# A change to a kernel

A Trainium2 kernel in Tile for eight cores. Each change is traced through the code before it is run; then its result is given, and at the end why.

## The inputs

From the reference program:

~~~python
D_MODEL = 1024
BATCH = 1
SEQ = 512
DEPTH = 2
N_META = 16
HG_HEADS = 8
HG_KDIM = 128
HG_VDIM = 128
HG_WIDTH = HG_HEADS * HG_VDIM
HG_QK_WIDTH = HG_HEADS * HG_KDIM
CHUNK = 16
AT_HEADS = 8
AT_HEAD_DIM = 64
AT_WIDTH = AT_HEADS * 2 * AT_HEAD_DIM
MIX_WIDTH = HG_WIDTH + AT_WIDTH
Q_BLOCK = 128
ROPE_THETA = 10000.0
NORM_EPS = 1e-6
F_FLOOR = 1e-30
IN_COLS = (HG_QK_WIDTH, HG_QK_WIDTH, HG_QK_WIDTH, HG_WIDTH, HG_WIDTH,
           AT_WIDTH, AT_WIDTH, AT_WIDTH, AT_WIDTH)
IN_WIDTH = 9216
kernel_name = "hymba_hgrn2_diffattn_encoder"
_drawn_inputs = setup_float32
def setup_float32(seed: int = 0) -> dict:
    key = jax.random.key(0)
    ks = jax.random.split(key, 10)
    f32 = jnp.float32
    return {
        "x": jax.random.normal(ks[0], (BATCH, SEQ, D_MODEL), f32),
        "meta_tokens": jax.random.normal(ks[1], (N_META, D_MODEL), f32),
        "norm_g": 1.0 + 0.02 * jax.random.normal(ks[2], (DEPTH, D_MODEL), f32),
        "w_in": jax.random.normal(ks[3], (DEPTH, D_MODEL, IN_WIDTH), f32) * D_MODEL ** -0.5,
        "hg_lb_logits": jax.random.normal(ks[4], (DEPTH, 2, HG_QK_WIDTH), f32),
        "hg_norm_g": 1.0 + 0.02 * jax.random.normal(ks[5], (DEPTH, HG_VDIM), f32),
        "diff_lambda": 0.1 * jax.random.normal(ks[6], (DEPTH, 4, AT_HEAD_DIM), f32),
        "diff_subln_g": 1.0 + 0.02 * jax.random.normal(ks[7], (DEPTH, 2 * AT_HEAD_DIM), f32),
        "w_out": jax.random.normal(ks[8], (DEPTH, MIX_WIDTH, D_MODEL), f32) * MIX_WIDTH ** -0.5,
        "final_norm_g": 1.0 + 0.02 * jax.random.normal(ks[9], (D_MODEL,), f32),
    }
def setup_float32(seed=0):
    import zlib
    import numpy as np
    out = dict(_drawn_inputs(seed))
    spreads = {}
    factors = {'hg_norm_g': 4.737, 'diff_subln_g': 6.23, 'final_norm_g': 2.855}
    for name, (base, spread) in spreads.items():
        noise = np.random.default_rng([zlib.crc32(name.encode()), seed]).standard_normal(out[name].shape)
        drawn = base * np.exp(spread * noise) if base else spread * noise
        out[name] = jnp.asarray(drawn.astype(out[name].dtype))
    for name, factor in factors.items():
        out[name] = (out[name] * factor).astype(out[name].dtype)
    return out
def setup_inputs():
    return {k: jnp.asarray(v).astype(jnp.bfloat16) for k, v in setup_float32(0).items()}
~~~

## The kernel

This version passes the check below.

~~~python
import math
import numpy as np
import ml_dtypes
from concourse import mybir
import concourse.bass as bass
from concourse.kernels.custom_comms import mesh
BF = mybir.dt.bfloat16
F32 = mybir.dt.float32
U8 = mybir.dt.uint8
I32 = mybir.dt.int32
ALU = mybir.AluOpType
ACTF = mybir.ActivationFunctionType
AX = mybir.AxisListType
GRP = [list(range(8))]
T = 528
NX = 512
PADT = 544
EPS = 1e-6
SLOTS = (1, 2, 0, 5, 6, 3, 7, 4, 8)
QT = [(j * 128, 128) for j in range(4)] + [(512, 16)]
LV = (1, 2, 4, 8, 16)
def input_shard_spec():
    return {}
def _tables():
    pos = np.concatenate([np.arange(16, 528), np.arange(16)]).astype(np.float32)
    inv = (10000.0 ** (-np.arange(0, 64, 2, dtype=np.float32) / 64)).astype(np.float32)
    ang = pos[None, :] * inv[:, None]
    c = np.tile(np.cos(ang), (4, 1)).astype(np.float32)
    s = np.tile(np.sin(ang), (4, 1)).astype(np.float32)
    cs = np.stack([c, s], axis=1)
    rot = np.zeros((128, 128), np.float32)
    for b in (0, 64):
        for i in range(32):
            rot[b + 32 + i, b + i] = -1.0
            rot[b + i, b + 32 + i] = 1.0
    ident = np.eye(128, dtype=np.float32)
    m4 = (np.arange(128)[:, None] % 32 == np.arange(128)[None, :] % 32).astype(np.float32)
    mats = np.stack([ident, rot, m4], axis=1).astype(ml_dtypes.bfloat16)
    masks = np.zeros((128, 6, 2, 160), np.uint8)
    s_ = np.arange(128)[:, None] % 32
    t_ = np.arange(160)[None, :] % 32
    for i, n in enumerate(LV):
        same = (s_ // (2 * n)) == (t_ // (2 * n))
        f = same & ((s_ // n) % 2 == 0) & ((t_ // n) % 2 == 1)
        b = same & ((s_ // n) % 2 == 1) & ((t_ // n) % 2 == 0)
        masks[:, i, 0] = f
        masks[:, i, 1] = b
    masks[:, 5, 0] = s_ == t_
    return cs, mats, masks
def kernel(tc, ins, outs):
    nc = tc.nc
    cs_np, mats_np, masks_np = _tables()
    cs_d = nc.inline_tensor(cs_np, name="cs_tab")
    mats_d = nc.inline_tensor(mats_np, name="mats_tab")
    masks_d = nc.inline_tensor(masks_np, name="masks_tab")
    pid = nc.sync.partition_id()
    from contextlib import ExitStack
    with ExitStack() as es:
        P = es.enter_context(tc.sbuf_pool(name="per", bufs=1))
        W2 = es.enter_context(tc.sbuf_pool(name="wk", bufs=2))
        PO = es.enter_context(tc.psum_pool(name="po", bufs=1))
        pp = {}
        PH = es.enter_context(tc.psum_pool(name="ph", bufs=1))
        PB = es.enter_context(tc.psum_pool(name="pb", bufs=2))
        def psum_phase(kind, tag):
            if pp:
                pp["es"].close()
            pe = pp["es"] = ExitStack()
            pa = pp["b"] = pe.enter_context(tc.psum_pool(name=f"p{kind}{tag}", bufs=2 if kind == "w" else 4))
            pp["ring"] = [PB, PB, PH] if kind == "w" else [PB] * 2 + [pa] * 4 + [PH]
            pp["i"] = 0
        es.callback(lambda: pp["es"].close())
        psum_phase("s", "i")
        def sm(shape=(128, 512), dt=F32):
            pool = pp["ring"][pp["i"] % len(pp["ring"])]
            pp["i"] += 1
            return pool.tile(list(shape), dt, name="sm")
        def sm_h():
            return PH.tile([128, 512], F32, name="sm")
        def lasting_only():
            pp["ring"] = [PB, PB, PH]
        def acc1():
            return PO.tile([128, 512], F32, name="o")
        dma = nc.sync.dma_start
        dma2 = nc.scalar.dma_start
        def log_tables():
            nc.scalar.preload_act_table_set("natural_log_exp_and_others")
        def tanh_tables():
            nc.scalar.preload_act_table_set("exp_and_others")
        es.enter_context(tc.manual_schedule(engines={mybir.EngineType.PE, mybir.EngineType.Activation}))
        log_tables()
        xn = P.tile([128, 4, 1024], BF, name="xn")
        xm = P.tile([16, 1024], BF, name="xm")
        mats = P.tile([128, 3, 128], BF, name="mats")
        vecs = P.tile([20, 128], BF, name="vecs")
        lbv = P.tile([4, 128], BF, name="lbv")
        xr = ins["x"][0].rearrange("(j p) d -> j p d", p=128)
        for j in range(4):
            dma(out=xn[:, j, :], in_=xr[j])
        dma2(out=mats[:], in_=mats_d[:, :, :])
        dma2(out=vecs[0:16, :], in_=ins["norm_g"][:, :].rearrange("l (k p) -> (l k) p", p=128))
        dma2(out=vecs[16:18, :], in_=ins["hg_norm_g"][:, :])
        dma2(out=vecs[18:20, :], in_=ins["diff_subln_g"][:, :])
        W = [[None] * 6 for _ in range(2)]
        masks = P.tile([128, 6, 2, 160], U8, name="masks")
        cst = P.tile([128, 2, T], F32, name="cst")
        def load_w(l):
            src = ins["w_in"][l].rearrange("(k p) c -> p k c", p=128)
            for g in range(5):
                w = P.tile([128, 8, 128], BF, name=f"w{l}_{g}")
                dma(out=w[:], in_=src[:, :, bass.ds(pid * 128 + SLOTS[g] * 1024, 128)])
                W[l][g] = w
                if l == 0 and g == 0:
                    dma(out=lbv[:], in_=ins["hg_lb_logits"][:, :, :].rearrange("l r c -> (l r) c")[:, bass.ds(pid * 128, 128)])
                    dma(out=xm[:], in_=ins["meta_tokens"][:, :])
                if l == 0 and g == 2:
                    dma(out=masks[:], in_=masks_d[:, :, :, :])
                if l == 0 and g == 3:
                    dma(out=cst[:], in_=cs_d[:, :, :])
            w = P.tile([128, 8, 4, 128], BF, name=f"w{l}_n")
            for g in range(4):
                dma(out=w[:, :, g, :], in_=src[:, :, bass.ds(pid * 128 + SLOTS[5 + g] * 1024, 128)])
            W[l][5] = w
        load_w(0)
        lamv = P.tile([128, 2, 4, 64], BF, name="lamv")
        dma(out=lamv[:].rearrange("p a b c -> p (a b c)"),
            in_=ins["diff_lambda"][:, :, :].rearrange("a b c -> (a b c)").unsqueeze(0).to_broadcast([128, 512]))
        xom = P.tile([16, 128], BF, name="xom")
        dma(out=xom[:], in_=ins["meta_tokens"][:, bass.ds(pid * 128, 128)])
        res0 = P.tile([128, 2, 256], BF, name="res0")
        for c in range(2):
            for g in range(4):
                dma(out=res0[32 * g:32 * g + 32, c, :], in_=ins["x"][0][bass.ds(pid * 32 + 256 * c, 32), 256 * g:256 * g + 256])
        wo = [None, None]
        def load_wo(l, gate=None):
            wo[l] = P.tile([128, 16, 1024], BF, name=f"wo{l}")
            src = ins["w_out"][l].rearrange("(k p) c -> p k c", p=128)
            for q in range(4):
                if gate is not None:
                    nc.gpsimd.tensor_copy(wo[l][0:1, 4 * q, 0:1], gate)
                dma(out=wo[l][:, 4 * q:4 * q + 4, :], in_=src[:, 4 * q:4 * q + 4, :])
        wo0c = P.tile([128, 16, 128], BF, name="wo0c")
        dma(out=wo0c[:], in_=ins["w_out"][0].rearrange("(k p) c -> p k c", p=128)[:, :, bass.ds(pid * 128, 128)])
        load_wo(0)
        load_w(1)
        gt = []
        for nm_, v in (("g1t", ins["norm_g"][1]), ("fgt", ins["final_norm_g"])):
            t = P.tile([128, 256], BF, name=nm_)
            for g in range(4):
                dma(out=t[32 * g:32 * g + 32, :], in_=v[256 * g:256 * g + 256].unsqueeze(0).to_broadcast([32, 256]))
            gt.append(t)
        ident = mats[:, 0, :]
        rot = mats[:, 1, :]
        halft = P.tile([128, 1], F32, name="half")
        nc.vector.memset(halft[:], 0.5)
        epst = P.tile([128, 1], F32, name="epst")
        nc.vector.memset(epst[:], EPS)
        def rsqrt(ss, nrow, ncol, denom, tag):
            y = P.tile([128, ncol], F32, name=f"ry{tag}")
            y = y[0:nrow, :]
            nc.scalar.activation(y, ss, ACTF.Ln, scale=1.0 / denom, bias=epst[0:nrow, :])
            nc.scalar.activation(y, y, ACTF.Exp, scale=-0.5)
            return y
        def newton_rsqrt(ss, nrow, ncol, denom, tag):
            v = P.tile([128, ncol], F32, name=f"nv{tag}")
            y = P.tile([128, ncol], F32, name=f"ny{tag}")
            a = P.tile([128, ncol], F32, name=f"na{tag}")
            it = P.tile([128, ncol], I32, name=f"ni{tag}")
            v, y, a, it = v[0:nrow, :], y[0:nrow, :], a[0:nrow, :], it[0:nrow, :]
            nc.vector.tensor_scalar(v, ss, 1.0 / denom, EPS, op0=ALU.mult, op1=ALU.add)
            nc.vector.tensor_scalar(it, v.bitcast(I32), 1, None, op0=ALU.logical_shift_right)
            nc.vector.tensor_scalar(y.bitcast(I32), it, -1, 0x5F3759DF, op0=ALU.mult, op1=ALU.add)
            for _ in range(2):
                nc.vector.scalar_tensor_tensor(a, y, -0.5, y, op0=ALU.mult, op1=ALU.mult)
                nc.vector.tensor_tensor(a, a, v, op=ALU.mult)
                nc.vector.scalar_tensor_tensor(y, a, 1.5, y, op0=ALU.add, op1=ALU.mult)
            return y
        zz = P.tile([128, 512], BF, name="zz")
        nc.gpsimd.memset(zz[:], 0.0)
        def fill(ps, n, cols=256):
            for _ in range(n):
                nc.tensor.matmul(ps[:, 0:cols], zz[:, 0:128], zz[:, 0:cols], start=True, stop=True)
        def warm(n, cols=512):
            fill(sm(), n, cols)
        warm(13)
        uxs = [None, None]
        def new_ux(c):
            return P.tile([128, 8, 256], BF, name=f"ux{c}")
        def new_um():
            return P.tile([128, 8, 16], BF, name="um")
        vt = P.tile([128, 20], F32, name="vt")
        vt_ps = sm((128, 1024), BF)
        nc.tensor.transpose(vt_ps[:, 0:20], vecs[:], ident[0:20, 0:20])
        nc.vector.tensor_copy(vt[:], vt_ps[:, 0:20])
        ssx = P.tile([128, 4], F32, name="ssx")
        Dx = P.tile([128, 4, 128], BF, name="Dx")
        rxs = [None, None]
        def xsq(j):
            jk = W2.tile([128, 1024], BF, name="jkx")
            if j != 1:
                nc.scalar.activation(jk[:], xn[:, j, :], ACTF.Square, accum_out=ssx[:, j:j + 1])
            else:
                nc.vector.scalar_tensor_tensor(jk[:], xn[:, j, :], 1.0, xn[:, j, :], op0=ALU.mult, op1=ALU.mult, accum_out=ssx[:, j:j + 1])
        def xrs(c):
            rx = rsqrt(ssx[:, 2 * c:2 * c + 2], 128, 2, 1024.0, f"x{c}")
            for j in (2 * c, 2 * c + 1):
                nc.vector.tensor_scalar(Dx[:, j, :], ident, rx[:, j % 2:j % 2 + 1], None, op0=ALU.mult)
        def xtr(c):
            uxs[c] = new_ux(c)
            for j in (2 * c, 2 * c + 1):
                sl = slice(128 * (j % 2), 128 * (j % 2) + 128)
                for h in range(2):
                    ps = sm()
                    for k in range(4):
                        nc.tensor.matmul(ps[:, 128 * k:128 * k + 128], xn[:, j, (4 * h + k) * 128:(4 * h + k) * 128 + 128], Dx[:, j, :], start=True, stop=True)
                    nv = 4 if h == 0 else 2
                    nc.vector.tensor_tensor(uxs[c][:, 4 * h:4 * h + nv, sl], ps[:, 0:128 * nv].rearrange("p (k t) -> p k t", k=nv),
                                            vt[:, 4 * h:4 * h + nv].unsqueeze(2).to_broadcast([128, nv, 128]), op=ALU.mult)
                    for k in range(nv, 4):
                        nc.scalar.activation(uxs[c][:, 4 * h + k, sl], ps[:, 128 * k:128 * k + 128], ACTF.Copy, scale=vt[:, 4 * h + k:4 * h + k + 1])
        xsq(0)
        xsq(1)
        xsq(2)
        xrs(0)
        xsq(3)
        xrs(1)
        xtr(0)
        tanh_tables()
        warm(2)
        xtr(1)
        jk = W2.tile([128, 1024], BF, name="jkx")
        ssm0 = P.tile([16, 1], F32, name="ssm0")
        nc.vector.scalar_tensor_tensor(jk[0:16, :], xm[:], 1.0, xm[:], op0=ALU.mult, op1=ALU.mult, accum_out=ssm0[:])
        rxm = newton_rsqrt(ssm0[:], 16, 1, 1024.0, "xm")
        Dm = P.tile([16, 16], BF, name="Dm")
        nc.vector.tensor_scalar(Dm[:], ident[0:16, 0:16], rxm, None, op0=ALU.mult)
        def meta_u(src, D, l):
            um_ = new_um()
            mps = sm()
            for k in range(8):
                nc.tensor.matmul(mps[:, 16 * k:16 * k + 16], src[:, k * 128:k * 128 + 128], D[:], start=True, stop=True)
            nc.vector.tensor_tensor(um_[:], mps[:, 0:128].rearrange("p (k t) -> p k t", k=8),
                                    vt[:, 8 * l:8 * l + 8].unsqueeze(2).to_broadcast([128, 8, 16]), op=ALU.mult)
            return um_
        lbd = P.tile([128, 2], F32, name="lbd")
        av = P.tile([128, 3, 2], F32, name="av")
        lam_init = [0.8 - 0.6 * math.exp(-0.3 * l) for l in range(2)]
        gains = P.tile([128, 2, 2], F32, name="gains")
        for l in range(2):
            nc.gpsimd.tensor_scalar(gains[:, l, 0:1], vt[:, 16 + l:17 + l], 0.5, None, op0=ALU.mult)
            nc.gpsimd.tensor_scalar(gains[:, l, 1:2], vt[:, 18 + l:19 + l], 0.5 * (1.0 - lam_init[l]), None, op0=ALU.mult)
        nlam = P.tile([128, 2], F32, name="nlam")
        ldot = P.tile([128, 4], F32, name="ldot")
        lprod = P.tile([128, 64], F32, name="lprod")
        lexp = P.tile([128, 2, 2], F32, name="lexp")
        m4f = P.tile([128, 128], F32, name="m4f")
        identf = P.tile([128, 128], F32, name="identf")
        h1 = P.tile([128, 2, 256], F32, name="h1")
        def late_setup():
            lb_ps = sm((128, 1024), BF)
            nc.tensor.transpose(lb_ps[:, 0:4], lbv[:], ident[0:4, 0:4])
            lbt = P.tile([128, 4], F32, name="lbt")
            nc.vector.tensor_copy(lbt[:], lb_ps[:, 0:4])
            nc.gpsimd.tensor_tensor(lbd[:], lbt[:, 2:4], lbt[:, 0:2], op=ALU.subtract)
            nc.scalar.activation(lbd[:], lbd[:], ACTF.Tanh, scale=0.5)
            nc.gpsimd.tensor_scalar(av[:, 0, :], lbd[:], -0.25, 0.25, op0=ALU.mult, op1=ALU.add)
            nc.gpsimd.tensor_scalar(av[:, 1, :], av[:, 0, :], -1.0, 1.0, op0=ALU.mult, op1=ALU.add)
            nc.gpsimd.tensor_scalar(av[:, 2, :], av[:, 0, :], -1.0, None, op0=ALU.mult)
            nc.gpsimd.tensor_copy(m4f[:], mats[:, 2, :])
            nc.gpsimd.tensor_copy(identf[:], ident)
            for l in range(2):
                for i in range(2):
                    nc.vector.scalar_tensor_tensor(lprod[:], lamv[:, l, 2 * i, :], 1.0, lamv[:, l, 2 * i + 1, :],
                                                   op0=ALU.mult, op1=ALU.mult, accum_out=ldot[:, 2 * l + i:2 * l + i + 1])
            nc.scalar.activation(lexp[:].rearrange("p a b -> p (a b)"), ldot[:], ACTF.Exp)
            nc.gpsimd.tensor_tensor(nlam[:], lexp[:, :, 1], lexp[:, :, 0], op=ALU.subtract)
            for l in range(2):
                nc.gpsimd.tensor_scalar(nlam[:, l:l + 1], nlam[:, l:l + 1], lam_init[l], None, op0=ALU.subtract)
        XP = P.tile([128, 2, PADT], BF, name="XP")
        XS = P.tile([128, 2, PADT], BF, name="XS")
        q0 = P.tile([128, PADT], BF, name="q0")
        for x in (XP, XS):
            nc.gpsimd.memset(x[:, :, T:PADT], 0.0)
        nc.gpsimd.memset(q0[:, T:PADT], 0.0)
        KF, QG = XS[:, 0, :], XS[:, 1, :]
        QF, KG = XP[:, 0, :], XP[:, 1, :]
        qks = {g: P.tile([128, PADT], BF, name=f"qr{g}") for g in (3, 4)}
        nc.gpsimd.memset(qks[3][:, T:PADT], 0.0)
        sos = [P.tile([128, 2, 5], F32, name=f"so{l}") for l in range(2)]
        for so_ in sos:
            nc.gpsimd.memset(so_[:], 1.0)
        SEG = ((0, 256), (256, T))
        SC = ((0, 1), (2, 3, 4))
        def cstart(c, g):
            return 128 * c + 32 * g if c < 4 else 512
        def layer(l, uxs, um):
            nq = 5 if l == 0 else 4
            def projT(g, s):
                ps = sm()
                for k in range(8):
                    nc.tensor.matmul(ps[:, 0:256], W[l][g][:, k, :], uxs[s][:, k, :], start=(k == 0), stop=(k == 7))
                if s == 1:
                    for k in range(8):
                        nc.tensor.matmul(ps[:, 256:272], W[l][g][:, k, :], um[0][:, k, :], start=(k == 0), stop=(k == 7))
                return ps
            Tt = P.tile([128, 2, T], F32, name="T1_")
            kdst = (XS[:, 0, :], XP[:, 1, :])
            def hg_gate(d, s):
                a0, a1 = SEG[s]
                n = a1 - a0
                ps = projT(d, s)
                th = W2.tile([128, 272], F32, name="th")
                nc.scalar.activation(th[:, 0:n], ps[:, 0:n], ACTF.Tanh, scale=0.5)
                if l == 0:
                    a, b, na = 0.5, 0.5, -0.5
                else:
                    a, b, na = (av[:, i, d:d + 1] for i in range(3))
                nc.scalar.activation(Tt[:, d, a0:a1], th[:, 0:n], ACTF.Identity, scale=a, bias=halft[:] if l == 0 else b)
                nc.vector.tensor_scalar(Tt[:, d, a0:a1], Tt[:, d, a0:a1], 1e-30, None, op0=ALU.max)
                nc.scalar.activation(kdst[d][:, a0:a1], th[:, 0:n], ACTF.Identity, scale=na, bias=halft[:] if l == 0 else a)
            def hg_q(s):
                a0, a1 = SEG[s]
                ps = projT(2, s)
                nc.scalar.copy(q0[:, a0:a1], ps[:, 0:a1 - a0])
                nc.vector.tensor_tensor(XP[:, 0, a0:a1], q0[:, a0:a1], Tt[:, 0, a0:a1], op=ALU.mult)
                nc.gpsimd.tensor_tensor(XS[:, 1, a0:a1], q0[:, a0:a1], Tt[:, 1, a0:a1], op=ALU.mult)
            hs = {}
            def update(s, n, Tc):
                a0 = SEG[s][0]
                L = (SEG[s][1] if n <= 8 else a0 + 256) - a0
                nb = L // n
                xb = XP[:, :, a0:a0 + L].rearrange("p a (b h n) -> p a b h n", h=2, n=n)[:, :, :, 1, :]
                xa = XS[:, :, a0:a0 + L].rearrange("p a (b h n) -> p a b h n", h=2, n=n)[:, :, :, 0, :]
                tv = Tc[:, :, 0:nb].rearrange("p a (b h) -> p a b h", h=2)
                shp = [128, 2, nb // 2, n]
                if n < 128:
                    nc.vector.tensor_tensor(xb, xb, tv[:, :, :, 0].unsqueeze(3).to_broadcast(shp), op=ALU.mult)
                    nc.gpsimd.tensor_tensor(xa, xa, tv[:, :, :, 1].unsqueeze(3).to_broadcast(shp), op=ALU.mult)
                else:
                    for d in range(2):
                        nc.vector.tensor_scalar(xb[:, d, 0, :], xb[:, d, 0, :], tv[:, d, 0, 0:1], None, op0=ALU.mult)
                        nc.vector.tensor_scalar(xa[:, d, 0, :], xa[:, d, 0, :], tv[:, d, 0, 1:2], None, op0=ALU.mult)
                Tn = P.tile([128, 2, nb // 2], F32, name=f"T{2 * n}_{s}")
                nc.vector.tensor_tensor(Tn[:], tv[:, :, :, 0], tv[:, :, :, 1], op=ALU.mult)
                return Tn
            def hg_levels(s):
                cs_ = SC[s]
                w = 32 * len(cs_)
                js = (2 * s, 2 * s + 1)
                Sc = P.tile([128, 2, w], BF, name=f"Sc{s}")
                nc.gpsimd.memset(Sc[:], 0.0)
                dg = sm()
                for ci, c in enumerate(cs_):
                    for d, k_ in enumerate((KF, KG)):
                        for g in range(4):
                            b = cstart(c, g)
                            nc.tensor.matmul(dg[32 * g:32 * g + 32, 32 * ci:32 * ci + 32], k_[:, b:b + 32], q0[:, b:b + 32],
                                             start=(d == 0), stop=(d == 1), tile_position=(0, 32 * g))
                nc.vector.copy_predicated(Sc[:, 0, :], masks[:, 5, 0, 0:w], dg[:, 0:w])
                Tc = Tt[:, :, SEG[s][0]:SEG[s][1]]
                for i, n in enumerate(LV):
                    pc = sm()
                    for d, (k_, q_) in enumerate(((KF, QF), (KG, QG))):
                        for ci, c in enumerate(cs_):
                            for g in range(4):
                                b = cstart(c, g)
                                o = w * d + 32 * ci
                                nc.tensor.matmul(pc[32 * g:32 * g + 32, o:o + 32], k_[:, b:b + 32], q_[:, b:b + 32],
                                                 start=True, stop=True, tile_position=(0, 32 * g))
                    Tn = update(s, n, Tc)
                    nc.vector.copy_predicated(Sc[:], masks[:, i, :, 0:w], pc[:, 0:2 * w].rearrange("p (a b) -> p a b", a=2))
                    Tc = Tn
                    yield
                o0 = 256 * s
                hs["Sd", s] = P.tile([128, 256], BF, name=f"Sds{s}")
                Sds = hs["Sd", s][:].rearrange("p (j t) -> p j t", j=2)
                for n in (32, 64):
                    Sd = sm()
                    for j in js:
                        for b in range(64 // n):
                            a0 = 2 * n * b
                            b0 = a0 + n
                            ca, cb = 128 * j + a0, 128 * j + b0
                            nc.tensor.matmul(Sd[a0:a0 + n, cb - o0:cb - o0 + n], KF[:, ca:ca + n], QF[:, cb:cb + n],
                                             start=True, stop=True, tile_position=(0, a0))
                            nc.tensor.matmul(Sd[b0:b0 + n, ca - o0:ca - o0 + n], KG[:, cb:cb + n], QG[:, ca:ca + n],
                                             start=True, stop=True, tile_position=(0, b0))
                    if n == 32:
                        for ji in range(2):
                            for d in range(2):
                                for g in range(4):
                                    o = Sd[32 * g:32 * g + 32, 128 * ji + 32 * g:128 * ji + 32 * g + 32]
                                    nc.tensor.matmul(o, ident[:, 32 * g:32 * g + 32], Sc[:, d, 32 * ji:32 * ji + 32],
                                                     start=(d == 0), stop=(d == 1), tile_position=(0, 32 * g))
                    Tc = update(s, n, Tc)
                    Sdr = Sd[:, 0:256].rearrange("p (j t) -> p j t", j=2)
                    for h in range(2):
                        c0 = 64 * (h if n == 32 else 1 - h)
                        nc.scalar.copy(Sds[64 * h:64 * h + 64, :, c0:c0 + 64], Sdr[64 * h:64 * h + 64, :, c0:c0 + 64])
                    yield
                if l == 0 and s == 1:
                    hs["mm"] = P.tile([16, 16], BF, name="Smm")
                    nc.gpsimd.tensor_tensor(hs["mm"][:], Sc[0:16, 0, 64:80], Sc[0:16, 1, 64:80], op=ALU.add)
                S1p = sm()
                for i in js:
                    j = i ^ 1
                    k_, q_ = (KF, QF) if i < j else (KG, QG)
                    nc.tensor.matmul(S1p[:, 128 * i - o0:128 * i - o0 + 128], k_[:, 128 * i:128 * i + 128], q_[:, 128 * j:128 * j + 128], start=True, stop=True)
                hs["T", s] = update(s, 128, Tc)
                hs["S1", s] = P.tile([128, 256], BF, name=f"S1s{s}")
                nc.scalar.copy(hs["S1", s][:], S1p[:, 0:256])
                yield
            def hg_cross():
                hs["S2"] = P.tile([128, 1024], BF, name="S2s")
                for hf in range(2):
                    S2p = sm()
                    for i in (2 * hf, 2 * hf + 1):
                        j0 = 2 if hf == 0 else 0
                        k_, q_ = (KF, QF) if hf == 0 else (KG, QG)
                        nc.tensor.matmul(S2p[:, 256 * (i % 2):256 * (i % 2) + 256], k_[:, 128 * i:128 * i + 128], q_[:, 128 * j0:128 * j0 + 256], start=True, stop=True)
                    (nc.scalar.copy if hf else nc.vector.tensor_copy)(hs["S2"][:, 512 * hf:512 * hf + 512], S2p[:])
                for d in range(2 if l == 0 else 1):
                    nc.vector.tensor_scalar(XP[:, d, 256:512], XP[:, d, 256:512], hs["T", 0][:, d, 0:1], None, op0=ALU.mult)
                yield
                Smf_p = sm()
                nc.tensor.matmul(Smf_p[0:16, :], KF[:, 512:528], QF[:, 0:512], start=True, stop=True)
                hs["mf"] = P.tile([16, 512], BF, name="Smf")
                nc.scalar.copy(hs["mf"][:], Smf_p[0:16, :])
                if l == 0:
                    Smb_p = sm()
                    for i in range(4):
                        nc.tensor.matmul(Smb_p[:, 16 * i:16 * i + 16], KG[:, 128 * i:128 * i + 128], QG[:, 512:528], start=True, stop=True)
                    hs["mb"] = P.tile([128, 64], BF, name="Smb")
                    nc.scalar.copy(hs["mb"][:], Smb_p[:, 0:64])
                yield
            qk = {g: qks[g] for g in (3, 4)}
            def rope_proj(g, s):
                a0, a1 = SEG[s]
                n = a1 - a0
                ps = projT(g, s)
                qc = W2.tile([128, 272], BF, name="qc")
                qs = W2.tile([128, 272], BF, name="qs")
                if g == 3 and s == 0:
                    qf = W2.tile([128, 272], F32, name="qf")
                    nc.scalar.copy(qf[:, 0:n], ps[:, 0:n])
                    src, eng = qf, nc.gpsimd
                else:
                    src, eng = ps, nc.vector
                eng.tensor_tensor(qc[:, 0:n], src[:, 0:n], cst[:, 0, a0:a1], op=ALU.mult)
                eng.tensor_tensor(qs[:, 0:n], src[:, 0:n], cst[:, 1, a0:a1], op=ALU.mult)
                return g, s, qc, qs
            def rope_mix(g, s, qc, qs):
                a0, a1 = SEG[s]
                n = a1 - a0
                pr = sm()
                nc.tensor.matmul(pr[:, 0:n], ident, qc[:, 0:n], start=True, stop=False)
                nc.tensor.matmul(pr[:, 0:n], rot, qs[:, 0:n], start=False, stop=True)
                nc.scalar.activation(qk[g][:, a0:a1], pr[:, 0:n], ACTF.Copy, scale=0.125 if g == 3 else 1.0)
            V = P.tile([128, 5, 2, 128], BF, name="V")
            G = P.tile([128, 5, 2, 128], BF, name="G")
            wn = W[l][5]
            def nat(j, part):
                ps = sm()
                for k in range(8):
                    nc.tensor.matmul(ps[:, 0:256], uxs[j // 2][:, k, 128 * (j % 2):128 * (j % 2) + 128], wn[:, k, 2 * part:2 * part + 2, :].rearrange("p a b -> p (a b)"),
                                     start=(k == 0), stop=(k == 7))
                src = ps[:, 0:256]
                if part == 0:
                    nc.scalar.copy(V[:, j, :, :].rearrange("p a b -> p (a b)"), src)
                else:
                    sg = W2.tile([128, 256], F32, name="sg")
                    nc.scalar.activation(sg[:], src, ACTF.Tanh, scale=0.5)
                    nc.vector.scalar_tensor_tensor(G[:, j, :, :].rearrange("p a b -> p (a b)"), sg[:], 1.0, src, op0=ALU.add, op1=ALU.mult)
            def nat_meta():
                ps = sm()
                gs = range(4) if l == 0 else range(2)
                for k in range(8):
                    for g in gs:
                        nc.tensor.matmul(ps[32 * g:32 * g + 16, 0:128], um[0][:, k, :], wn[:, k, g, :], start=(k == 0), stop=(k == 7), tile_position=(0, 32 * g))
                for g in range(2):
                    nc.scalar.copy(V[0:16, 4, g, :], ps[32 * g:32 * g + 16, 0:128])
                if l == 0:
                    for g in range(2):
                        src = ps[64 + 32 * g:80 + 32 * g, 0:128]
                        sg = W2.tile([128, 256], F32, name="sg")
                        nc.scalar.activation(sg[0:16, 0:128], src, ACTF.Tanh, scale=0.5)
                        nc.vector.scalar_tensor_tensor(G[0:16, 4, g, :], sg[0:16, 0:128], 1.0, src, op0=ALU.add, op1=ALU.mult)
            rp = {}
            lev = [None, None]
            def op_g0(s): hg_gate(0, s)
            def op_g1(s): hg_gate(1, s)
            def op_q(s):
                hg_q(s)
                lev[s] = hg_levels(s)
            def op_r3(s): rp[3, s] = rope_proj(3, s)
            def op_r4(s): rp[4, s] = rope_proj(4, s)
            def op_m3(s): rope_mix(*rp[3, s])
            def op_m4(s): rope_mix(*rp[4, s])
            def op_s(s): next(lev[s])
            def op_V(j): nat(j, 0)
            def op_G(j): nat(j, 1)
            def op_um(_): um.append(meta_u(xm, Dm, 0) if l == 0 else meta_u(umn[0], ident[0:16, 0:16], 1))
            def op_nm(_): nat_meta()
            def op_late(_): late_setup()
            hgx = hg_cross()
            def op_x(_): next(hgx)
            ops = dict(g0=op_g0, g1=op_g1, q=op_q, r3=op_r3, r4=op_r4, m3=op_m3, m4=op_m4, s=op_s, V=op_V, G=op_G, um=op_um, nm=op_nm,
                       late=op_late, x=op_x)
            if l == 0:
                plan = """g0:0 g1:0 q:0 r3:0 s:0 um:1 g0:1 s:0 g1:1 s:0 q:1 s:0 r4:0 s:1 s:0 r3:1 s:1 s:0 V:0 m3:0 r4:1 s:1 s:0 V:1 m4:0 s:1 s:0 G:0 m3:1 G:1 s:1
                    m4:1 late:0 s:1 G:2 b:0 s:1 nm:0 s:1 G:3"""
                plan2 = """S:4 e0:4 x:0 V:2 S:0 x:0 e0:0 e1:0 d:0 V:3 Tr:4 ev:4 S:1 ho:0 e0:1 e1:1 d:1 S:2 hq:0 PV:4 Tr:0 ev:0 e0:2 e1:2 d:2 w:2 Tr:1 ev:1 ho:1
                    PV:0 S:3 hq:1 om:0 PV:1 e0:3 e1:3 nw:0 d:3 fH:0 w:3 Tr:2 ev:2 log:0 PV:2 w:2 Tr:3 ev:3 tH:0 fA:0 mg:0 tA:0 PV:3 fB:0 mx:0 p0:0 pA:0"""
            else:
                plan = """g0:0 g1:0 q:0 r3:0 s:0 r4:0 s:0 m3:0 G:0 s:0 m4:0 G:1 s:0 V:0 s:0 V:1 s:0 s:0 s:0 um:1 g0:1 g1:1 q:1 r3:1
                    s:1 r4:1 s:1 wo:1 m3:1 G:2 s:1 m4:1 G:3 s:1 b:0 nm:0 s:1 V:2 s:1"""
                plan2 = """S:0 e0:0 e1:0 d:0 s:1 V:3 s:1 S:1 x:0 e0:1 e1:1 d:1 x:0 Tr:0 S:2 ev:0 ho:0 hq:0 ho:1 e0:2 e1:2 d:2 Tr:1 ev:1
                    PV:0 S:3 hq:1 PV:1 e0:3 e1:3 nw:0 d:3 fH:0 w:3 Tr:2 ev:2 log:0 PV:2 w:2 Tr:3 ev:3 tH:0 fA:0 tA:0 PV:3 fB:0 p0:0 pA:0"""
            ops["wo"] = lambda _: load_wo(1, um[0][0:1, 0, 0:1])
            def op_w(n):
                R["pre"] = sm()
                fill(R["pre"], n)
            ops["w"] = op_w
            ops["b"] = lambda _: lasting_only()
            ops["log"] = lambda _: log_tables()
            if l:
                psum_phase("s", f"a{l}")
            for i_, o in enumerate(plan.split()):
                nm_, v_ = o.split(":")
                ops[nm_](int(v_))
                if i_ == 0:
                    yield
            psum_phase("w", f"b{l}")
            qr, kr = qk[3], qk[4]
            so = sos[l]
            po = acc1()
            bigs = [pp["b"].tile([128, 1024], F32, name="big") for _ in range(2)]
            oas = {0: po[:, 0:256], 1: bigs[0][:, 768:1024]}
            R = {}
            OM = P.tile([16, 2, 128], F32, name="OM")
            at = {}
            def S(j):
                t0, n = QT[j]
                e = at[j] = {}
                if j == 4:
                    e["ps"] = bigs[0:1]
                    for c in range(2):
                        for a, b in ((0, 512), (512, 528)):
                            nc.tensor.matmul(bigs[0][32 * c:32 * c + 32, a:b], qr[64 * c:64 * c + 64, 512:544], kr[64 * c:64 * c + 64, a:b], start=True, stop=True,
                                             tile_position=(64 * c, 32 * c))
                    n = 64
                else:
                    e["ps"] = bigs
                    for c in range(2):
                        for a, b in ((0, 512), (512, 528)):
                            nc.tensor.matmul(bigs[c][0:n, a:b], qr[64 * c:64 * c + 64, t0:t0 + n], kr[64 * c:64 * c + 64, a:b], start=True, stop=True,
                                             tile_position=(64 * c, 0))
                e["n"] = n
                for nm_ in ("sums", "nm", "rr"):
                    e[nm_] = W2.tile([128, 2], F32, name=nm_)
                e["D"] = W2.tile([128, 2, 128], BF, name="D")
                e["P"] = [W2.tile([128, T], BF, name=f"p{c}") for c in range(len(e["ps"]))]
            def soft(j, c):
                e = at[j]
                n = e["n"]
                ps, nm, sums, rr, D = e["ps"][c], e["nm"], e["sums"], e["rr"], e["D"]
                nc.vector.reduce_max(nm[0:n, c:c + 1], ps[0:n, 0:T], axis=AX.X, negate=True)
                nc.scalar.activation(e["P"][c][0:n, :], ps[0:n, 0:T], ACTF.Exp, bias=nm[0:n, c:c + 1], accum_out=sums[0:n, c:c + 1])
                if j == 4:
                    nc.vector.reciprocal(rr[0:64, 0:1], sums[0:64, 0:1])
                    sel = mats[:, 2, 0:16]
                    nc.vector.tensor_scalar(D[0:32, 0, 0:16], sel[0:32, :], rr[0:32, 0:1], None, op0=ALU.mult)
                    nc.vector.tensor_scalar(D[32:64, 0, 0:16], sel[32:64, :], rr[32:64, 0:1], nlam[32:64, l:l + 1], op0=ALU.mult, op1=ALU.mult)
            def soft_d(j):
                e = at[j]
                sums, rr, D = e["sums"], e["rr"], e["D"]
                nc.vector.reciprocal(rr[:], sums[:])
                eng = nc.vector if j == 3 else nc.gpsimd
                eng.tensor_scalar(D[:, 0, :], ident, rr[:, 0:1], None, op0=ALU.mult)
                eng.tensor_scalar(D[:, 1, :], ident, rr[:, 1:2], nlam[:, l:l + 1], op0=ALU.mult, op1=ALU.mult)
            def Tr(j):
                e = at[j]
                n, pn, D = e["n"], QT[j][1], e["D"]
                nP = len(e["P"])
                ptp = e["ptp"] = R.pop("pre", None) or sm()
                for kt in range(4):
                    for c in range(nP):
                        nc.tensor.matmul(ptp[:, 128 * kt:128 * kt + pn], e["P"][c][0:n, 128 * kt:128 * kt + 128], D[0:n, c, 0:pn], start=(c == 0), stop=(c == nP - 1))
                ptp2 = e["ptp2"] = po[:, 384:512]
                for c in range(nP):
                    nc.tensor.matmul(ptp2[0:16, 0:pn], e["P"][c][0:n, 512:528], D[0:n, c, 0:pn], start=(c == 0), stop=(c == nP - 1))
            def ev(j):
                e = at[j]
                pn = QT[j][1]
                src = e["ptp"][:].rearrange("p (a b) -> p a b", a=4)
                pts = e["pts"] = P.tile([128, 4, 128], BF, name=f"pts{j % 3}")
                nc.vector.tensor_copy(pts[:, 0:3, 0:pn], src[:, 0:3, 0:pn])
                nc.scalar.copy(pts[:, 3, 0:pn], src[:, 3, 0:pn])
                pts2 = e["pts2"] = P.tile([16, 128], BF, name=f"pts2{j % 3}")
                nc.scalar.copy(pts2[:, 0:pn], e["ptp2"][0:16, 0:pn])
            def PV(j):
                e = at[j]
                pn = QT[j][1]
                i = 0 if j == 4 else j // 2
                o = oas[i][:, 128 * (j % 2):128 * (j % 2) + 128] if j < 4 else po[0:16, 256:384]
                for kt in range(4):
                    nc.tensor.matmul(o, e["pts"][:, kt, 0:pn], V[:, kt, 1, :], start=(kt == 0), stop=False)
                nc.tensor.matmul(o, e["pts2"][:, 0:pn], V[0:16, 4, 1, :], start=False, stop=True)
                if j == 4:
                    nc.scalar.copy(OM[:, 1, :], o)
                sq_acc(o, pn, 1, j)
            def sq_acc(o, n, half, j):
                jk = W2.tile([128, 128], BF, name="jk")
                nc.scalar.activation(jk[0:n, :], o, ACTF.Square, accum_out=so[0:n, half, j:j + 1])
            def hg_out(h):
                oh = R["oh"]
                for j in (2 * h, 2 * h + 1):
                    o = oh[:, 128 * j:128 * j + 128]
                    s, jj = j // 2, j % 2
                    nc.tensor.matmul(o, hs["Sd", s][:, 128 * jj:128 * jj + 128], V[:, j, 0, :], start=True, stop=False)
                    nc.tensor.matmul(o, hs["S1", s][:, 128 * (1 - jj):128 * (1 - jj) + 128], V[:, j ^ 1, 0, :], start=False, stop=False)
                    for i in ((2, 3) if j < 2 else (0, 1)):
                        nc.tensor.matmul(o, hs["S2"][:, 256 * i + 128 * jj:256 * i + 128 * jj + 128], V[:, i, 0, :], start=False, stop=False)
                    nc.tensor.matmul(o, hs["mf"][:, 128 * j:128 * j + 128], V[0:16, 4, 0, :], start=False, stop=True)
            def hg_meta():
                om = bigs[1][0:16, 640:768]
                for i in range(4):
                    nc.tensor.matmul(om, hs["mb"][:, 16 * i:16 * i + 16], V[:, i, 0, :], start=(i == 0), stop=False)
                nc.tensor.matmul(om, hs["mm"][:], V[0:16, 4, 0, :], start=False, stop=True)
                nc.scalar.copy(OM[:, 0, :], om)
                sq_acc(om, 16, 0, 4)
            def hg_sq(h):
                for j in (2 * h, 2 * h + 1):
                    sq_acc(R["oh"][:, 128 * j:128 * j + 128], 128, 0, j)
            def finish(O, half, js, name):
                if name == "B":
                    y = rsqrt(so[:, half, js[0]:js[-1] + 1], 128, len(js), 128.0, f"o{name}")
                else:
                    y = R["y"][:, 5 * half + js[0]:5 * half + js[-1] + 1]
                M = P.tile([128, len(js), 128], BF, name=f"M{name}")
                for i, j in enumerate(js):
                    nc.vector.scalar_tensor_tensor(M[:, i, :], O[:, 128 * i:128 * i + 128], y[:, i:i + 1], G[:, j, half, :], op0=ALU.mult, op1=ALU.mult)
                def rest():
                    tp = sm((128, 1024), BF)
                    for i in range(len(js)):
                        nc.tensor.transpose(tp[:, 128 * i:128 * i + 128], M[:, i, :], ident)
                    nh = len(js) // 2
                    mx = P.tile([128, 8, nh, 32], BF, name=f"mx{name}")
                    nc.scalar.activation(mx[:].rearrange("p r h t -> p h r t"),
                                         tp[:, 0:256 * nh].rearrange("p (h r t) -> p h r t", h=nh, r=8), ACTF.Copy, scale=gains[:, l, half:half + 1])
                    r = P.tile([128, 8, 32 * nh], BF, name=f"r{name}")
                    mesh.tile_mesh_alltoall_device(tc, r[:], mx[:].rearrange("p r h t -> p r (h t)"), replica_groups=GRP)
                    return r
                return rest
            def meta_gate():
                y = R["y"][0:16, :]
                Mm = P.tile([16, 2, 128], BF, name="Mm")
                for half in range(2):
                    nc.vector.scalar_tensor_tensor(Mm[:, half, :], OM[:, half, :], y[:, 5 * half + 4:5 * half + 5], G[0:16, 4, half, :], op0=ALU.mult, op1=ALU.mult)
                return Mm
            def meta_mix(Mm):
                tpm = sm((128, 1024), BF)
                for half in range(2):
                    nc.tensor.transpose(tpm[:, 16 * half:16 * half + 16], Mm[:, half, :], ident[0:16, 0:16])
                mxm = P.tile([128, 2, 16], BF, name="mxm")
                nc.vector.tensor_tensor(mxm[:], tpm[:, 0:32].rearrange("p (a b) -> p a b", a=2),
                                        gains[:, l, :].unsqueeze(2).to_broadcast([128, 2, 16]), op=ALU.mult)
                evm = P.tile([128, 8, 32], BF, name="evm")
                mesh.tile_mesh_allgather_device(tc, evm[:], mxm[:].rearrange("p a b -> p (a b)"), "R p f -> S p R f", replica_groups=GRP)
                return evm
            def out_start(c):
                pf = bigs[1][:, 0:256] if c else sm_h()
                if l == 0:
                    nc.tensor.matmul(pf[:, 0:256], ident, res0[:, c, :], start=True, stop=False)
                else:
                    nc.tensor.matmul(pf[:, 0:256], identf[:], h1[:, c, :], start=True, stop=False)
                return pf
            def out_half(pf, ev, half, c):
                for r in range(8):
                    for g in range(4):
                        nc.tensor.matmul(pf[32 * g:32 * g + 32, 0:256], ev[:, r, 32 * c:32 * c + 32], wo[l][:, 8 * half + r, 256 * g:256 * g + 256],
                                         start=False, stop=(half == 1 and r == 7), tile_position=(0, 32 * g))
            ops["S"] = S
            ops["e0"] = lambda j: soft(j, 0)
            ops["e1"] = lambda j: soft(j, 1)
            ops["d"] = soft_d
            ops["Tr"], ops["ev"], ops["PV"] = Tr, ev, PV
            def op_ho(h):
                if h == 0:
                    R["oh"] = sm_h()
                    pp["ring"] = [PB]
                    fill(R["oh"], 4)
                hg_out(h)
            def op_hq(h): hg_sq(h)
            def op_nw(_): R["y"] = newton_rsqrt(so[:].rearrange("p a b -> p (a b)"), 128, 10, 128.0, "so")
            def op_om(_): hg_meta()
            def op_fA(_): R["fA"] = finish(oas[0], 1, (0, 1), "A")
            def op_fB(_): R["fB"] = finish(oas[1], 1, (2, 3), "B")
            def op_fH(_): R["fH"] = finish(R["oh"], 0, (0, 1, 2, 3), "H")
            def op_mg(_): R["Mm"] = meta_gate()
            def op_mx(_): R["evm"] = meta_mix(R["Mm"])
            def op_t(x):
                def f(_): R["r" + x] = R["f" + x]()
                return f
            def op_p0(_):
                R["pf0"] = out_start(0)
                out_half(R["pf0"], R["rH"], 0, 0)
            def op_pA(_): out_half(R["pf0"], R["rA"], 1, 0)
            ops.update(p0=op_p0, pA=op_pA, ho=op_ho, hq=op_hq, nw=op_nw, om=op_om, mg=op_mg, mx=op_mx, fA=op_fA, fB=op_fB, fH=op_fH, tA=op_t("A"), tB=op_t("B"), tH=op_t("H"),)
            for o in plan2.split():
                nm_, v_ = o.split(":")
                ops[nm_](int(v_))
            R.update(start=out_start, outp=out_half, tB=R["fB"])
            yield R
        umn = []
        def meta_out(evm):
            pm = sm()
            for i in range(16):
                half, r = i // 8, i % 8
                nc.tensor.matmul(pm[0:16, 0:128], evm[:, r, 16 * half:16 * half + 16], wo0c[:, i, :], start=(i == 0), stop=(i == 15))
            hm = P.tile([16, 128], F32, name="hm")
            nc.vector.tensor_tensor(hm[:], pm[0:16, 0:128], xom[:], op=ALU.add)
            hma = P.tile([16, 8, 128], F32, name="hma")
            mesh.tile_mesh_allgather_device(tc, hma[:], hm[:], "R p f -> S p R f", replica_groups=GRP)
            hmf = hma[:].rearrange("p a b -> p (a b)")
            jk = W2.tile([128, 1024], BF, name="jkx")
            ssm = P.tile([16, 1], F32, name="ssm")
            nc.vector.scalar_tensor_tensor(jk[0:16, :], hmf, 1.0, hmf, op0=ALU.mult, op1=ALU.mult, accum_out=ssm[:])
            ym = newton_rsqrt(ssm[:], 16, 1, 1024.0, "m")
            umn.append(P.tile([16, 1024], BF, name="umn"))
            nc.vector.tensor_scalar(umn[0][:], hmf, ym, None, op0=ALU.mult)
        def n_sq(pf, tag):
            jk = W2.tile([128, 256], BF, name="jkf")
            fs = P.tile([128, 1], F32, name=f"fs{tag}")
            nc.scalar.activation(jk[:], pf[:, 0:256], ACTF.Square, accum_out=fs[:])
            return fs
        def n_sum(fs):
            fps = sm()
            nc.tensor.matmul(fps[:, 0:1], m4f[:], fs[:], start=True, stop=True)
            return fps
        def n_scale(pf, fps, gtile, tag):
            fr = rsqrt(fps[:, 0:1], 128, 1, 1024.0, f"f{tag}")
            ob = P.tile([128, 256], BF, name=f"ob{tag}")
            nc.vector.scalar_tensor_tensor(ob[:], pf[:, 0:256], fr, gtile[:], op0=ALU.mult, op1=ALU.mult)
            return ob
        def gather_u(c, pf, ob):
            nc.vector.tensor_copy(h1[:, c, :], pf[:, 0:256])
            tp = sm((128, 1024), BF)
            for b in range(2):
                nc.tensor.transpose(tp[:, 128 * b:128 * b + 128], ob[:, 128 * b:128 * b + 128], ident)
            us = P.tile([128, 8, 32], BF, name=f"us{c}")
            nc.scalar.copy(us[:].rearrange("p (g b) t -> p b g t", b=2), tp[:, 0:256].rearrange("p (b g t) -> p b g t", b=2, g=4))
            uxs1[c] = new_ux(c)
            mesh.tile_mesh_allgather_device(tc, uxs1[c][:], us[:], "R p k t -> S p k (R t)", replica_groups=GRP)
        oev = P.tile([128, 2, 8, 256], BF, name="xn")
        def emit(c, pf, ob):
            mesh.tile_mesh_allgather_device(tc, oev[:, c, :, :], ob[:], "R p f -> S p R f", replica_groups=GRP)
            orr = outs[0][0][256 * c:256 * c + 256, :].rearrange("(r t) c -> t r c", r=8)
            for g in range(4):
                (dma2 if g % 2 and c else dma)(out=orr[:, :, 256 * g:256 * g + 256], in_=oev[32 * g:32 * g + 32, c, :, :])
        def finish_layer(l, lay, use, nxt):
            R = next(lay)
            pf0 = R["pf0"]
            fs0 = n_sq(pf0, "0")
            rB = R["tB"]()
            fps0 = n_sum(fs0)
            ob0 = n_scale(pf0, fps0, gt[l], "0")
            pf1 = R["start"](1)
            R["outp"](pf1, R["rH"], 0, 1)
            use(0, pf0, ob0)
            R["outp"](pf1, rB, 1, 0)
            fs1 = n_sq(pf1, "1")
            fps1 = n_sum(fs1)
            if l == 0:
                meta_out(R["evm"])
            ob1 = n_scale(pf1, fps1, gt[l], "1")
            use(1, pf1, ob1)
            nxt()
        uxs1 = [None, None]
        lay0 = layer(0, uxs, [])
        next(lay0)
        lay1 = layer(1, uxs1, [])
        def begin1():
            tanh_tables()
            next(lay1)
        finish_layer(0, lay0, gather_u, begin1)
        finish_layer(1, lay1, emit, lambda: None)
~~~

## The check

Each version is built for the chip and then run in the instruction-level simulator with its race detector on. The run must end, and the outputs must be finite and agree with the reference within bounds. A version can fail by a data race, a semaphore race, a deadlock, NaN or inf, wrong values, a read of memory that it has not written, or a refusal by the build. The simulator fills memory that was never written with NaN and refuses most reads of bytes that still belong to an earlier tile. Tile gives a tile its slot at its first write; tiles of one tag take their slots in the order in which the code first writes them, while other ready work may be reordered; a deadlock over slots is found when the kernel is built. The race detector takes semaphore waits and drains, with what follows from them, as order. Queue order serves between TensorE's matmuls and transposes, except in the row-tile case below; on another engine it does not order a compute instruction's write after an earlier compute instruction's read, whatever the distance. It also counts as data races, when nothing orders them, two engines on one PSUM bank and 32-partition quadrant, reads included; two matmuls from different row tiles of one tiling mode into one bank and quadrant; and two Pool instructions in which different Q7 cores both read or both write the same 16 partitions, the cores being counted from each operand's start partition. A wait on an engine's compute instruction covers its earlier compute instructions. Most reads of SBUF or PSUM bytes last written under another tensor's name are refused, padding included.

## Change 1, to the kernel above

~~~diff
--- before.py
+++ after.py
@@ -508,20 +508,21 @@
                        late=op_late, x=op_x)
             if l == 0:
                 plan = """g0:0 g1:0 q:0 r3:0 s:0 um:1 g0:1 s:0 g1:1 s:0 q:1 s:0 r4:0 s:1 s:0 r3:1 s:1 s:0 V:0 m3:0 r4:1 s:1 s:0 V:1 m4:0 s:1 s:0 G:0 m3:1 G:1 s:1
-                    m4:1 late:0 s:1 G:2 b:0 s:1 nm:0 s:1 G:3"""
-                plan2 = """S:4 e0:4 x:0 V:2 S:0 x:0 e0:0 e1:0 d:0 V:3 Tr:4 ev:4 S:1 ho:0 e0:1 e1:1 d:1 S:2 hq:0 PV:4 Tr:0 ev:0 e0:2 e1:2 d:2 w:2 Tr:1 ev:1 ho:1
-                    PV:0 S:3 hq:1 om:0 PV:1 e0:3 e1:3 nw:0 d:3 fH:0 w:3 Tr:2 ev:2 log:0 PV:2 w:2 Tr:3 ev:3 tH:0 fA:0 mg:0 tA:0 PV:3 fB:0 mx:0 p0:0 pA:0"""
+                    m4:1 late:0"""
+                plan2 = """S:4 s:1 e0:4 G:2 S:0 s:1 e0:0 e1:0 nm:0 d:0 V:2 s:1 S:1 V:3 x:0 e0:1 e1:1 d:1 x:0 G:3 Tr:4 ev:4 Tr:0 S:2 ev:0 ho:0 hq:0 ho:1
+                    PV:4 e0:2 e1:2 d:2 Tr:1 ev:1 PV:0 S:3 hq:1 om:0 PV:1 e0:3 e1:3 nw:0 d:3 w:3 Tr:2 ev:2 log:0 PV:2 w:2 Tr:3 ev:3 fH:0 PV:3 tH:0 fB:0 fA:0 w:4 tA:0
+                    p0:0 tB:0 pA:0 mg:0 mx:0"""
             else:
                 plan = """g0:0 g1:0 q:0 r3:0 s:0 r4:0 s:0 m3:0 G:0 s:0 m4:0 G:1 s:0 V:0 s:0 V:1 s:0 s:0 s:0 um:1 g0:1 g1:1 q:1 r3:1
-                    s:1 r4:1 s:1 wo:1 m3:1 G:2 s:1 m4:1 G:3 s:1 b:0 nm:0 s:1 V:2 s:1"""
-                plan2 = """S:0 e0:0 e1:0 d:0 s:1 V:3 s:1 S:1 x:0 e0:1 e1:1 d:1 x:0 Tr:0 S:2 ev:0 ho:0 hq:0 ho:1 e0:2 e1:2 d:2 Tr:1 ev:1
-                    PV:0 S:3 hq:1 PV:1 e0:3 e1:3 nw:0 d:3 fH:0 w:3 Tr:2 ev:2 log:0 PV:2 w:2 Tr:3 ev:3 tH:0 fA:0 tA:0 PV:3 fB:0 p0:0 pA:0"""
+                    s:1 r4:1 s:1 wo:1 m3:1 s:1 m4:1"""
+                plan2 = """S:0 s:1 e0:0 e1:0 G:2 s:1 d:0 nm:0 S:1 s:1 G:3 e0:1 e1:1 d:1 V:2 s:1 Tr:0 ev:0 V:3 s:1 S:2 x:0 e0:2 e1:2 d:2 x:0 Tr:1 ev:1 PV:0
+                    ho:0 ho:1 S:3 hq:0 hq:1 PV:1 e0:3 e1:3 nw:0 d:3 w:3 Tr:2 ev:2 log:0 PV:2 w:2 Tr:3 ev:3 fH:0 PV:3 tH:0 fB:0 fA:0 w:4 tA:0 p0:0 tB:0 pA:0"""
+            ops["b"] = lambda _: lasting_only()
             ops["wo"] = lambda _: load_wo(1, um[0][0:1, 0, 0:1])
             def op_w(n):
                 R["pre"] = sm()
                 fill(R["pre"], n)
             ops["w"] = op_w
-            ops["b"] = lambda _: lasting_only()
             ops["log"] = lambda _: log_tables()
             if l:
                 psum_phase("s", f"a{l}")
@@ -641,7 +642,7 @@
                 for i, j in enumerate(js):
                     nc.vector.scalar_tensor_tensor(M[:, i, :], O[:, 128 * i:128 * i + 128], y[:, i:i + 1], G[:, j, half, :], op0=ALU.mult, op1=ALU.mult)
                 def rest():
-                    tp = sm((128, 1024), BF)
+                    tp = (R.pop("pre", None) or sm())[:].bitcast(BF)
                     for i in range(len(js)):
                         nc.tensor.transpose(tp[:, 128 * i:128 * i + 128], M[:, i, :], ident)
                     nh = len(js) // 2
@@ -710,7 +711,7 @@
             for o in plan2.split():
                 nm_, v_ = o.split(":")
                 ops[nm_](int(v_))
-            R.update(start=out_start, outp=out_half, tB=R["fB"])
+            R.update(start=out_start, outp=out_half)
             yield R
         umn = []
         def meta_out(evm):
@@ -762,7 +763,7 @@
             R = next(lay)
             pf0 = R["pf0"]
             fs0 = n_sq(pf0, "0")
-            rB = R["tB"]()
+            rB = R["rB"]
             fps0 = n_sum(fs0)
             ob0 = n_scale(pf0, fps0, gt[l], "0")
             pf1 = R["start"](1)
~~~

### Trace

1. The diff, in its order.
   - Layer 0 `plan` now ends at `m4:1 late:0`. `G:2 b:0 nm:0 G:3` and three `s:1` leave it.
   - Layer 0 `plan2` takes those ops in, except `b:0`, and reorders S, e0/e1, d, Tr, ev, PV, x. This touches pool tags `sm`, `p0`, `p1`, `D`, `pts*` and the tiles `bigs`.
   - Layer 1 `plan` and `plan2` are changed the same way.
   - The line defining `ops["b"]` moves. No plan calls `b` any more.
   - `rest()` takes its PSUM tile from `R.pop("pre", None) or sm()`, bitcast to BF.
   - `R.update` drops `tB`, and `finish_layer` reads `R["rB"]`.

2. Generator counts. `hg_levels` yields 5 + 2 + 1 = 8 times. Layer 0 `s:1`: five in `plan` and three in `plan2`, which gives 8. Layer 1 `s:1`: three in `plan`, then after S:0, G:2, S:1, V:2 and V:3, again 8. Each layer has two `x:0`, both after its eighth `s:0` and its eighth `s:1`, so `hs["T", 0]` and the scaled XP/XS are complete. No StopIteration arises. V, G and nm each occur once per index, before PV, ho and the finish ops that read them.

3. Phase change without `b:0`. `psum_phase("w", ...)` closes the 4-buffer pool and opens `big` with two tiles of 2 banks. Could an `sm` tile of the closed pool be read after that? In `hg_levels`, `dg`, `pc`, `Sd` and `S1p` are each consumed before the `yield`; `rope_proj` returns only SBUF tiles. `late_setup` uses `lb_ps` on the spot. Nothing outlives the pool. Ring afterwards: `[PB, PB, PH]`, that is 2 + 1 = 3 banks.

4. `rest()`: with w:4 before tA:0, `pre` is a [128,512] F32 tile of one bank, and as BF it spans 1024 columns. For A, transposes write columns 0:256 and the activation reads `tp[:, 0:256]`. For H, four transposes write 0:512 and the read is 0:512. The fill and the transposes are both on TensorE, so queue order serves. Transpose output dtype equals its input dtype. Whether the builder widens the last dimension in `bitcast(BF)` is not printed; the kernel's own bitcasts keep the element size. This stays a small open risk.

5. `rB`: `op_t("B")` is in `ops`, `tB:0` occurs in both plans after `fB:0`, and it writes `R["rB"]`. The name exists when `finish_layer` reads it.

6. `pts` tags. `pts{j % 3}` in pool `per`, bufs=1. j=4 and j=1 share `pts1`: ev:4, then PV:4, then ev:1, so the reader precedes the reuse. j=0 and j=3 share `pts0`: PV:0 precedes ev:3. This closes.

7. The wk tags, bufs=2. `e["P"] = [W2.tile([128, T], BF, name=f"p{c}") ...]`. Layer 0 first writes of tag `p0`:
   - e0:4: first slot.
   - e0:0: second slot.
   - e0:1: third tile; it needs the j=4 or the j=0 tile released.

   The last reader of j=4's `p0` is `Tr(4)` (`e["P"][c][0:n, ...]` as stationary operand); of j=0's it is `Tr(0)`. The old plan ran `Tr:4 ev:4` before `e0:1`. The new one reads `S:1 V:3 x:0 e0:1 e1:1 d:1 x:0 G:3 Tr:4 ev:4 Tr:0`. So the Exp of e0:1 waits for Tr:4, which is later in the code. Is that fatal? ScalarE and TensorE are separate queues, so TensorE may run ahead, provided it can reach Tr:4 without a ScalarE instruction placed after e0:1.

8. TensorE between S:1 and Tr:4. Both engines are named in `tc.manual_schedule(engines={PE, Activation})`, so each keeps the order of the code.
   - V:3: its tile is drained by `nc.scalar.copy`, before e0:1. Free.
   - first x:0: two `S2p` tiles, one drained by VectorE and one by ScalarE, both before e0:1. Free.
   - second x:0: `Smf_p = sm()`, drained by `nc.scalar.copy(hs["mf"][:], ...)`, after e0:1 on ScalarE. Held.
   - same op, `l == 0`: `Smb_p = sm()`, drained by `nc.scalar.copy(hs["mb"][:], ...)`. Held.
   - G:3: `ps = sm()`, read by the Tanh on ScalarE, and by a VectorE op that needs its result `sg`. Held.
   - Tr:4: `ptp = R.pop("pre", None) or sm()`. No `w` has run, so this is a fourth `sm()`.

9. Slots for the fourth tile. Ring index by residue:
   - Smf on PB, Smb on PB, G:3 on PH, ptp on PB: both PB slots held.
   - Smf on PB, Smb on PH, G:3 on PB, ptp on PB: both held.
   - Smf on PH, Smb on PB, G:3 on PB, ptp on PH: the one PH slot held.

   Every residue blocks. `ho:0`, which changes the ring, comes later.

10. The cycle: Exp of e0:1 waits for a `p0` slot, hence for Tr:4's matmuls. Tr:4's first matmul waits for an `sm` slot, hence for ScalarE's copy of `Smf_p`, or for the `Smb_p` copy or G:3's Tanh. Those stand behind the Exp of e0:1 on ScalarE. Tr:0 offers no way out, since it follows Tr:4 on TensorE. VectorE and GpSimd may be reordered freely, but no link of this cycle is theirs. The Trainium skill, on the PSUM page, states that ScalarE's queue is strict FIFO, so the copy cannot pass the Exp on the chip either.

11. Could the third `p0` tile have somewhere else to go? The pool is `tc.sbuf_pool(name="wk", bufs=2)`, and j=4 creates one P tile, `p0` (`range(len(e["ps"]))` is 1), with j=0 creating `p0` and `p1`. `p0` is exactly full at e0:1, while `p1` has room. The tag holds.

12. Layer 1, same question. e0:0 and e0:1 fill the two slots; `Tr:0` comes before e0:2. Then `Tr:1` comes before e0:3. No such wait. Its x:0 tiles before e0:2 are drained in order, and the second pair after e0:2 depends on nothing later. Layer 1 closes.

13. Tail of layer 0. `sm_h()` in p0:0 waits for `oh`, whose last reader is `fH`, earlier. With ring `[PB]`, w:3/Tr:2, w:2/Tr:3, tH, w:4/tA, tB and mx each drain before needing a third slot. This closes.

14. Weighing. The layer 0 cycle over `p0` and the three `sm` banks rests on printed buffer counts and two fixed engine orders, and it is independent of the schedule of the other engines. It would be found when slots are allotted during the build. The bitcast is a lesser doubt, and no race or wrong value was found ahead of it. The forecast is a deadlock.

Verdict before the run: it deadlocks (chance of passing: 5 in 100).

### Result

The version deadlocked.

~~~text
concourse.bass_interp.DeadlockException: Deadlock detected!
Tile p0_1143 (needed by I-1167, InstActivation from kernel.py::569) is waiting for a slot of tag 'p0' (without tag= or offset=, a tile's tag is its name) of pool 'wk' (bufs=2); all of that tag's slots are held by p0_1051, p0_993.
Tile sm_1196 (needed by I-1197, InstMatmult from kernel.py::589) is waiting for a slot of tag 'sm' (without tag= or offset=, a tile's tag is its name) of pool 'pb' (bufs=2); all of that tag's slots are held by sm_1173, sm_1177.
If the tiles on a line above must be live at the same time, raise bufs= for their tag or give some of them another tag.
Core 0, ins I-1169, InstActivation from kernel.py::569 deadlocked waiting for instruction I-1167, InstActivation from kernel.py::569 to start in instruction I-1169
Core 0, ins I-1170, InstReciprocal from kernel.py::578 deadlocked waiting for instruction I-1167, InstActivation from kernel.py::569 to complete in instruction I-1170
Core 0, ins I-1170, InstReciprocal from kernel.py::578 deadlocked waiting for instruction I-1169, InstActivation from kernel.py::569 to complete in instruction I-1170
Core 0, ins I-1171, InstTensorScalarPtr from kernel.py::580 deadlocked waiting for instruction I-1170, InstReciprocal from kernel.py::578 to complete in instruction I-1171
Core 0, ins I-1172, InstTensorScalarPtr from kernel.py::581 deadlocked waiting for instruction I-1170, InstReciprocal from kernel.py::578 to complete in instruction I-1172
Core 0, ins I-1176, InstTensorCopy from kernel.py::428 deadlocked waiting for instruction I-1169, InstActivation from kernel.py::569 to start in instruction I-1176
Core 0, ins I-1183, InstTensorCopy from kernel.py::434 deadlocked waiting for instruction I-1176, InstTensorCopy from kernel.py::428 to start in instruction I-1183
Core 0, ins I-1194, InstActivation from kernel.py::472 deadlocked waiting for instruction I-1183, InstTensorCopy from kernel.py::434 to start in instruction I-1194
[cut]
~~~

## Trying a fix

Steps 7 to 10 found it: `p0_1143` is `e0:1`'s tile; `p0_993` and `p0_1051` belong to `e0:4` and `e0:0`; `sm_1196` is `Tr:4`'s `ptp`, behind `sm_1173` and `sm_1177`. The message is cut. A repair must put `Tr:4` before `e0:1` in layer 0's `plan2`.

~~~diff
--- before.py
+++ after.py
@@ -510,5 +510,5 @@
                 plan = """g0:0 g1:0 q:0 r3:0 s:0 um:1 g0:1 s:0 g1:1 s:0 q:1 s:0 r4:0 s:1 s:0 r3:1 s:1 s:0 V:0 m3:0 r4:1 s:1 s:0 V:1 m4:0 s:1 s:0 G:0 m3:1 G:1 s:1
                     m4:1 late:0"""
-                plan2 = """S:4 s:1 e0:4 G:2 S:0 s:1 e0:0 e1:0 nm:0 d:0 V:2 s:1 S:1 V:3 x:0 e0:1 e1:1 d:1 x:0 G:3 Tr:4 ev:4 Tr:0 S:2 ev:0 ho:0 hq:0 ho:1
+                plan2 = """S:4 s:1 e0:4 G:2 S:0 s:1 e0:0 e1:0 nm:0 d:0 V:2 s:1 S:1 V:3 x:0 Tr:4 ev:4 e0:1 e1:1 d:1 x:0 G:3 Tr:0 S:2 ev:0 ho:0 hq:0 ho:1
                     PV:4 e0:2 e1:2 d:2 Tr:1 ev:1 PV:0 S:3 hq:1 om:0 PV:1 e0:3 e1:3 nw:0 d:3 w:3 Tr:2 ev:2 log:0 PV:2 w:2 Tr:3 ev:3 fH:0 PV:3 tH:0 fB:0 fA:0 w:4 tA:0
                     p0:0 tB:0 pA:0 mg:0 mx:0"""
~~~

`Tr:4` now waits only for work placed before `e0:1`, and its matmuls free a `p0` slot and a `D` slot. `ev:4` drains `ptp` before the later Exp. `pts1` stays held until `PV:4`, still ahead of `ev:1`. `e0:2` and `e0:3` follow `Tr:0` and `Tr:1`, and the number of `sm` calls is unchanged. The remaining risks are the widening `bitcast(BF)` and the changed order of the collectives, which the deadlock may have hidden; both look small. Chance of passing: 85 in 100.

The patched version passed the check.

The run confirms that the reordered layer 0 passes the check; the patched version was not run on a chip, and no hunk was tested alone. It cures the fault, giving up only the placing of `Tr:4 ev:4` behind `e0:1`. The "must put `Tr:4` before `e0:1`" in the text before the patch is too strong: moving the second `x:0` and `G:3` behind `Tr:4`, or a third `p0` slot if SBUF has room, would also break the cycle.

## Why change 1 failed

A new tile of a full tag waits for the last reader of an earlier one, so where a manual schedule fixes the order of the writer's engine, that reader must be issuable without anything queued behind the new tile's writer. The code fixes both engine orders with `tc.manual_schedule`; the slot counts come from code and message. The original plan was protected because it ran `Tr:4` before `e0:1`. The patched version restores that order and keeps `Tr:0` before `e0:2`.

On a chip. The build stops while the instructions are being ordered, so no program exists and nothing reaches a chip.

The trace in hindsight. The forecast of the trace was right, and by the true cause. Steps 7 to 10 decided it. Step 9 left the ring residue open; since `psum_phase("w", ...)` set `pp["i"] = 0`, nine `sm()` tiles precede `Smf_p`: three for `s:1`, one each for `G:2`, `nm:0`, `V:2` and `V:3`, and two `S2p`. Index 9 is the step's first case, and the two `pb` holders in the message agree.

Step 12 is false in "the second pair after e0:2": in layer 1 the second `x:0` creates one tile, `Smf_p`, because `Smb_p` stands under `if l == 0`. Its conclusion stands.

The bitcast doubt of step 4, left on an unprinted builder rule, is settled for the check by the patched version, which keeps that line and passes.

To carry over. When ops are reordered under a manual schedule, check for each rotating tag that the last reader of the tile to be replaced can be issued before the new writer, counting also the PSUM slots which that reader needs and which instructions behind the writer would free them.
